# A change to a kernel

A Trainium2 kernel in Tile. Each change is traced through the code before it is run; then its result is given, and at the end why.

## The inputs

From the reference program:

~~~python
D_MODEL = 1024
BATCH = 1
SEQ = 512
DEPTH = 1
DEC_BATCH = 1
DEC_SEQ = 512
PAST_LEN = 128
N_HEADS = 16
N_KV_HEADS = 4
HEAD_DIM = 64
Q_PER_KV = N_HEADS // N_KV_HEADS
WINDOW = 128
BLOCK = 128
N_BUCKETS = 32
MAX_DISTANCE = 128
ATTN_Q = N_HEADS * HEAD_DIM
ATTN_KV = N_KV_HEADS * HEAD_DIM
NEG_INF = -1e30
SSM_WIDTH = D_MODEL
SSM_GROUP = 16
SSM_GROUPS = SSM_WIDTH // SSM_GROUP
SSM_STATE = 64
N_DIR = 2
DT_MIN = 0.001
DT_MAX = 0.1
D_FF = 4 * D_MODEL
EPS = 1e-6
IN_SPLITS = (ATTN_Q, ATTN_Q + ATTN_KV, ATTN_Q + 2 * ATTN_KV,
             ATTN_Q + 2 * ATTN_KV + SSM_WIDTH,
             ATTN_Q + 2 * ATTN_KV + SSM_WIDTH + D_MODEL)
IN_COLS = ATTN_Q + 2 * ATTN_KV + SSM_WIDTH + 2 * D_MODEL
kernel_name = "hybrid_s5_window_gqa_encoder"
_drawn_inputs = setup_inputs
def setup_inputs(seed: int = 0) -> dict:
    key = jax.random.key(seed)
    ks = jax.random.split(key, 24)
    nrm = jax.random.normal
    f32 = jnp.float32
    G, P, C = SSM_GROUPS, SSM_STATE, SSM_GROUP
    lam_im_base = jnp.broadcast_to(jnp.pi * jnp.arange(P, dtype=f32), (DEPTH, N_DIR, G, P))
    return {
        "x_prompt": nrm(ks[0], (BATCH, SEQ, D_MODEL), f32),
        "x_sample": nrm(ks[1], (DEC_BATCH, DEC_SEQ, D_MODEL), f32),
        "rel_table": 0.2 * nrm(ks[2], (N_BUCKETS, N_HEADS), f32),
        "ln1": 1.0 + 0.02 * nrm(ks[3], (DEPTH, D_MODEL), f32),
        "w_in": nrm(ks[4], (DEPTH, D_MODEL, IN_COLS), f32) * D_MODEL ** -0.5,
        "q_gain": 1.0 + 0.02 * nrm(ks[5], (DEPTH, HEAD_DIM), f32),
        "k_gain": 1.0 + 0.02 * nrm(ks[6], (DEPTH, HEAD_DIM), f32),
        "sink": 0.5 * nrm(ks[7], (DEPTH, N_HEADS), f32),
        "lam_re": -0.5 + 0.01 * nrm(ks[8], (DEPTH, N_DIR, G, P), f32),
        "lam_im": lam_im_base + 0.01 * nrm(ks[9], (DEPTH, N_DIR, G, P), f32),
        "log_dt": jax.random.uniform(ks[10], (DEPTH, N_DIR, G), f32,
                                     math.log(DT_MIN), math.log(DT_MAX)),
        "b_re": nrm(ks[11], (DEPTH, N_DIR, G, P, C), f32) * (2.0 * C) ** -0.5,
        "b_im": nrm(ks[12], (DEPTH, N_DIR, G, P, C), f32) * (2.0 * C) ** -0.5,
        "c_re": nrm(ks[13], (DEPTH, N_DIR, G, C, P), f32) * (2.0 * P) ** -0.5,
        "c_im": nrm(ks[14], (DEPTH, N_DIR, G, C, P), f32) * (2.0 * P) ** -0.5,
        "d_skip": nrm(ks[15], (DEPTH, SSM_WIDTH), f32),
        "w_glu": nrm(ks[16], (DEPTH, D_MODEL, D_MODEL), f32) * D_MODEL ** -0.5,
        "b_glu": 0.01 * nrm(ks[17], (DEPTH, D_MODEL), f32),
        "w_out": nrm(ks[18], (DEPTH, D_MODEL, D_MODEL), f32) * D_MODEL ** -0.5,
        "ln2": 1.0 + 0.02 * nrm(ks[19], (DEPTH, D_MODEL), f32),
        "w_up": nrm(ks[20], (DEPTH, D_MODEL, D_FF), f32) * D_MODEL ** -0.5,
        "w_down": nrm(ks[21], (DEPTH, D_FF, D_MODEL), f32) * D_FF ** -0.5,
    }
def setup_inputs(seed=0):
    import zlib
    import numpy as np
    out = dict(_drawn_inputs(seed))
    spreads = {}
    factors = {'rel_table': 4.861,
     'ln1': 8.0,
     'q_gain': 8.0,
     'k_gain': 8.0,
     'sink': 8.0,
     'lam_re': 64.0,
     'lam_im': 19.862,
     'log_dt': 160.856,
     'b_re': 38.84,
     'b_im': 39.208,
     'c_re': 37.603,
     'c_im': 39.056,
     'b_glu': 64.0,
     'ln2': 8.66}
    for name, (base, spread) in spreads.items():
        noise = np.random.default_rng([zlib.crc32(name.encode()), seed]).standard_normal(out[name].shape)
        drawn = base * np.exp(spread * noise) if base else spread * noise
        out[name] = __import__('jax').numpy.asarray(drawn.astype(out[name].dtype))
    for name, factor in factors.items():
        out[name] = (out[name] * factor).astype(out[name].dtype)
    return out
~~~

## The kernel

This version passes the check below. Parts that the changes do not touch are left out, as marked.

~~~python
import math
from contextlib import ExitStack
import numpy as np
import concourse.bass as bass
import concourse.tile as tile
from concourse import mybir
from concourse.masks import make_identity
from concourse._compat import with_exitstack
F32 = mybir.dt.float32
F32R = mybir.dt.float32r
I32 = mybir.dt.int32
AF = mybir.ActivationFunctionType
ALU = mybir.AluOpType
AX = mybir.AxisListType
P = 128
D = 1024
SEQ = 512
NTOK = 1024
NT = NTOK // P
KT = D // P
NSEQ = 2
HALF = 512
CB = 256
N_HEADS = 16
N_KV = 4
G = 4
# ... lines 27 to 29 left out
N_BUCKETS = 32
MAX_DISTANCE = 128
NEG_INF = -1e30
LINE = 512
GROUPS = 64
STATE = 64
CH = 16
T = 8
NCHUNK = SEQ // T
SB = 8
LATE = 3
SI = 4
SG = 4
SH = 2
# ... lines 44 to 50 left out
ROUND_MAGIC = 12582912.0
TWO_PI_1 = 6.28125
TWO_PI_2 = 0.0019350051879882812
TWO_PI_3 = 3.0199159819567e-07
@with_exitstack
def hybrid_layer(ctx, tc, x, xT, rel, onehot, ln1, w_qkv, w_ug, q_gain, k_gain, sink, lam_re, lam_im, log_dt,
                 b_re, b_im, c_re, c_im, d_skip, w_glu, b_glu, w_out, ln2, w_up, w_down, out):
    nc = tc.nc
    V, S, PE, GP, SP = nc.vector, nc.scalar, nc.tensor, nc.gpsimd, nc.sync
    DRAM, PSUM = bass.MemoryType.DRAM, bass.MemoryType.PSUM
    const = ctx.enter_context(tc.tile_pool(name="const", bufs=1))
    small = ctx.enter_context(tc.tile_pool(name="small", bufs=4))
    dram = ctx.enter_context(tc.tile_pool(name="dram", bufs=1, space=DRAM))
    front = ExitStack()
    ps_acc = front.enter_context(tc.tile_pool(name="ps_acc", bufs=3, space=PSUM))
    ps_s = front.enter_context(tc.tile_pool(name="ps_s", bufs=2, space=PSUM))
    ps_t = front.enter_context(tc.tile_pool(name="ps_t", bufs=2, space=PSUM))
    ps_o = front.enter_context(tc.tile_pool(name="ps_o", bufs=1, space=PSUM))
    opers = ExitStack()
    def acc():
        return ps_acc.tile([P, 512], F32, tag="acc", name="acc")
    def tps():
        return ps_t.tile([P, 512], F32, tag="tps", name="tps")
    def sps():
        return ps_s.tile([P, 512], F32, tag="sps", name="sps")
# ... lines 76 to 82 stand in the diff
    gs_scr = dram.tile([KT, P, NTOK], F32, name="gs_scr")
    mix_scr = dram.tile([KT, P, NTOK], F32, name="mix_scr")
    x1_scr = dram.tile([NTOK, D], F32, name="x1_scr")
    a_scr = dram.tile([7, P, NPAIR, HALF], F32, name="a_scr")
    rs_scr = dram.tile([NSEQ, N_HEADS, HALF], F32, name="rs_scr")
    line_one = dram.tile([N_HEADS, LINE], F32, name="line_one")
    line_scr = dram.tile([N_HEADS, P, LINE], F32, name="line_scr")
    ident = const.tile([P, P], F32, name="ident")
    make_identity(nc, ident)
# ... lines 92 to 96 left out
    nsink = const.tile([P, N_HEADS], F32, name="nsink")
    def load_column(src, sub):
        hi = cpool.tile([P, KT, P], F32R, tag="c_hi", name="c_hi")
        lo = cpool.tile([P, KT, P], F32R, tag="c_lo", name="c_lo")
        for i in range(2):
            sl = slice(i * KT // 2, (i + 1) * KT // 2)
            raw = cpool.tile([P, KT // 2, P], F32, tag="c_raw", name="c_raw")
            SP.dma_start(raw, src[:, sl, :])
            S.copy(hi[:, sl, :], raw)
            sub(lo[:, sl, :], raw, hi[:, sl, :].bitcast(F32))
        return hi, lo
    def mm3(ps, a, b, first, last):
        PE.matmul(ps, a[0], b[0], start=first, stop=False)
        PE.matmul(ps, a[0], b[1], start=False, stop=False)
        PE.matmul(ps, a[1], b[0], start=False, stop=last)
    def proj_T(w, m, act):
        ps = acc()
# ... lines 114 to 120 left out
    class Gate:
# ... lines 122 to 132 left out
        def multiply(self, n):
            for i in range(self.k, min(self.k + n, 6 * KT)):
# ... lines 135 to 137 left out
                PE.matmul(self.ps[s], self.w[p == 2][:, k, :], hT[s][p == 1][:, k, :],
                          start=i % (3 * KT) == 0, stop=i % (3 * KT) == 3 * KT - 1)
            self.k += n
        def evacuate(self, s):
            if s == 0:
                self.sg = evp.tile([P, NTOK], F32, tag="ev", name="sg")
            if self.kind == "ga":
                S.activation(self.sg[:, s * HALF:(s + 1) * HALF], self.ps[s], AF.Sigmoid)
            else:
                S.copy(self.sg.rearrange("p (t s k) -> p t s k", t=T, s=NSEQ)[:, :, s, :],
                       self.ps[s].rearrange("p (k t) -> p t k", t=T))
            if s == 1:
                S.dma_start((ga_scr if self.kind == "ga" else gs_scr)[self.c], self.sg)
        def whole(self):
            for i in range(2):
                self.load(i)()
            for s in range(NSEQ):
# ... lines 155 to 158 left out
    def u_store(c, up):
        for t in range(T):
            SP.dma_start(u_scr[t, :, c * 8:(c + 1) * 8].rearrange("c g k -> g c k"),
                         up[:, t].rearrange("p s k -> p (s k)"))
    hpool_cm = tc.tile_pool(name="hpool", bufs=1, side="right")
    hpool = hpool_cm.__enter__()
    hT = [[hpool.tile([P, KT, HALF], F32R, name=f"hT{s}_{i}") for i in range(2)] for s in range(NSEQ)]
    evp_cm = tc.tile_pool(name="evp", bufs=2)
    evp = evp_cm.__enter__()
    cpool_cm = tc.tile_pool(name="cpool", bufs=2)
# ... lines 169 to 182 stand in the diff
        lr, li, ldt = c64("lr"), c64("li"), c64("ldt")
        for d in range(2):
            S.dma_start(ldt[d * 64:(d + 1) * 64, :], log_dt[d:d + 1, :].to_broadcast([64, GROUPS]))
        S.dma_start(li, lam_im)
        S.dma_start(lr, lam_re)
        ln1_sb = xin.tile([P, KT], F32, name="ln1_sb", bufs=1)
        S.dma_start(ln1_sb, ln1)
        ones = xin.tile([P, P], F32, name="ones", bufs=1)
        V.memset(ones, 1.0)
        V.memset(lbt, 0.0)
        rows, columns, first_w = {}, {}, []
        def x_rows(s):
            for t in range(s * 4, s * 4 + 4):
                rows[t] = xin.tile([P, D], F32, tag="xt", name="xt", bufs=4)
                SP.dma_start(rows[t], x[t * P:(t + 1) * P, :])
        def x_columns(s):
            for k in range(KT):
# ... lines 200 to 205 stand in the diff
            first_w.append((raw, [xin.tile([P, KT, P], F32R, tag=tag, name=tag) for tag in ("uw_hi", "uw_lo")]))
        x_columns(0)
# ... lines 208 to 213 stand in the diff
        SP.dma_start(nsink, sink.to_broadcast([P, N_HEADS]))
        def exp_exact(dst, src):
            n, r, q = c64("ex_n"), c64("ex_r"), c64("ex_q")
            V.tensor_scalar(r, src, -87.0, 88.5, op0=ALU.max, op1=ALU.min)
            V.tensor_scalar(n, r, 1.0 / math.log(2.0), ROUND_MAGIC, op0=ALU.mult, op1=ALU.add)
            V.tensor_scalar_add(n, n, -ROUND_MAGIC)
            V.scalar_tensor_tensor(r, n, -LN2_HI, r, op0=ALU.mult, op1=ALU.add)
            V.scalar_tensor_tensor(r, n, -LN2_LO, r, op0=ALU.mult, op1=ALU.add)
            V.tensor_scalar(q, r, 1.0 / 5040.0, 1.0 / 720.0, op0=ALU.mult, op1=ALU.add)
            V.tensor_mul(q, q, r)
            for cf in (1.0 / 120.0, 1.0 / 24.0, 1.0 / 6.0, 0.5, 1.0):
                V.scalar_tensor_tensor(q, q, cf, r, op0=ALU.add, op1=ALU.mult)
            V.tensor_scalar_add(q, q, 1.0)
            bits = sc.tile([P, GROUPS], I32, tag="ex_i", name="ex_i")
            V.tensor_scalar(bits, n, 127.0, 8388608.0, op0=ALU.add, op1=ALU.mult)
            V.tensor_mul(dst, q, bits.bitcast(F32))
        dt, mag, ang, kk = c64("dt"), c64("mag"), c64("ang"), c64("kk")
        root, spread_ps = {}, {}
        def row_root(t):
            junk = xin.tile([P, D], F32, tag="rn_junk", name="rn_junk", bufs=1)
            ss = small.tile([P, 1], F32, tag="ss", name="ss")
            S.activation(junk, rows[t], AF.Square, scale=D ** -0.5, accum_out=ss)
# ... lines 236 to 247 stand in the diff
            hi, lo = [q[:, k, :] for q in hT[s]]
            S.copy(hi, xn)
            return lambda: V.tensor_sub(lo, xn, hi.bitcast(F32))
        def weight_half(raw, w, i):
            sl = slice(i * KT // 2, (i + 1) * KT // 2)
            S.copy(w[0][:, sl, :], raw)
            return lambda: V.tensor_sub(w[1][:, sl, :], raw, w[0][:, sl, :].bitcast(F32))
        second_w = [cpool.tile([P, KT, P], F32R, tag=tag, name=tag) for tag in ("c_hi", "c_lo")]
        second_raw = []
        for i in range(2):
            raw = cpool.tile([P, KT // 2, P], F32, tag="c_raw", name="c_raw")
            SP.dma_start(raw, w_ug[U_BLK + 2][:, i * KT // 2:(i + 1) * KT // 2, :])
            second_raw.append(raw)
        ups = [evp.tile([P, T, NSEQ, NCHUNK], F32, tag="ev", name="up") for c in range(2)]
# ... lines 262 to 285 stand in the diff
                for c in range(2):
                    out_ps[c, s] = acc()
                for k in range(KT):
# ... lines 289 to 299 stand in the diff
                        u_out(k - 1, 0, out_ps[k - 1, 0])
                    if s == 1 and k in (3, 5):
                        w_los.append(weight_half(second_raw[k // 2 - 1], second_w, k // 2 - 1))
                    for p in range(3):
                        for c in range(2):
                            PE.matmul(out_ps[c, s], first_w[c][1][p == 2][:, k, :], hT[s][p == 1][:, k, :],
# ... lines 306 to 311 stand in the diff
            for c in range(2):
                u_out(c, 1, out_ps[c, 1])
            V.tensor_mul(mag, lr, dt)
            exp_exact(mag, mag)
            pr = sc.tile([P, 9, GROUPS], F32, name="pr")
            pi = sc.tile([P, 9, GROUPS], F32, name="pi")
            V.memset(pr[:, 0, :], 1.0)
            V.memset(pi[:, 0, :], 0.0)
            V.tensor_mul(sh, sh, sh)
            V.tensor_scalar(sh, sh, -2.0, 1.0, op0=ALU.mult, op1=ALU.add)
            V.tensor_mul(pr[:, 1, :], mag, sh)
            V.tensor_mul(pi[:, 1, :], mag, sn)
            tm1, tm2 = [sc.tile([P, 4, GROUPS], F32, name=n) for n in ("tm1", "tm2")]
            for n in (1, 2, 4):
                a, b = slice(1, n + 1), slice(n + 1, 2 * n + 1)
                tr, ti = [t[:, n:n + 1, :].to_broadcast([P, n, GROUPS]) for t in (pr, pi)]
                t1, t2 = tm1[:, 0:n], tm2[:, 0:n]
                V.tensor_mul(t1, pr[:, a, :], tr)
                V.tensor_mul(t2, pi[:, a, :], ti)
                V.tensor_sub(pr[:, b, :], t1, t2)
                V.tensor_mul(t1, pr[:, a, :], ti)
                V.tensor_mul(t2, pi[:, a, :], tr)
                V.tensor_add(pi[:, b, :], t1, t2)
            V.tensor_scalar_add(nr, pr[:, 1, :], -1.0)
            V.tensor_mul(fr, nr, lr)
            V.tensor_mul(tn, pi[:, 1, :], li)
            V.tensor_add(fr, fr, tn)
            V.tensor_mul(fr, fr, den)
            V.tensor_mul(fi, pi[:, 1, :], lr)
# ... lines 341 to 352 stand in the diff
        V.tensor_scalar_mul(nsink, nsink, -1.0)
    hst_cm = tc.tile_pool(name="hst", bufs=1, side="right")
    hp = hst_cm.__enter__()
    if True:
        h = hp.tile([P, NCHUNK, 2, GROUPS, NSEQ], F32, name="h")
        GP.memset(h[:, 0], 0.0)
        a8r = hp.tile([P, 2, GROUPS, NSEQ], F32, name="a8r")
        a8i = hp.tile([P, 2, GROUPS, NSEQ], F32, name="a8i")
# ... lines 361 to 368 stand in the diff
            for s in range(NSEQ):
                ps = proj_T(w, 0, hT[s])
                S.copy(up[:, :, s, :], ps.rearrange("p (k t) -> p t k", t=T))
            u_store(c, up)
# ... lines 373 to 431 stand in the diff
                            PE.transpose(ps[:, i * P:(i + 1) * P],
                                         bpre[:, i // SH, gp * SH + i % SH].rearrange("p t c -> p (t c)"), ident)
                        S.copy(bm.rearrange("p r g n -> p (r g n)"), ps)
                        ps = sps()
# ... lines 436 to 476 stand in the diff
    def head_rms(ps, pool):
        psv = ps.rearrange("p (h d) -> p h d", h=G)
        sq = pool.tile([P, G, HD], F32, tag="sq", name="sq", bufs=1)
        S.activation(sq, psv, AF.Square, scale=HD ** -0.5)
        def power():
            ms = small.tile([P, G], F32, tag="ms", name="ms")
            V.reduce_sum(ms, sq, axis=AX.X)
            rq = small.tile([P, G], F32, tag="rq", name="rq")
            GP.tensor_scalar_add(ms, ms, EPS)
            GP.tensor_tensor(rq, ms, neg_half[:, 0:G], op=ALU.pow)
            return psv, rq
        return power
    class Block:
        def __init__(self, src, homes):
            self.src, self.homes, self.w = src, homes, []
        def piece(self, i):
# ... lines 493 to 496 left out
            sl = slice(i % 2 * 2, i % 2 * 2 + 2)
            raw = cpool.tile([P, 2, CB], F32, tag="c_raw", name="w_raw")
            SP.dma_start(raw, self.src[:, i * 2:i * 2 + 2, :])
            S.copy(hi[:, sl, :], raw)
            return lambda: V.tensor_sub(lo[:, sl, :], raw, hi[:, sl, :].bitcast(F32))
        def multiply(self, ps, act, col, i0, i1):
            for i in range(i0, min(i1, 3 * KT)):
                k, p = divmod(i, 3)
                PE.matmul(ps, act[p == 2][:, k, col:col + P], self.w[k // 4][p == 1][:, k % 4, :],
                          start=i == 0, stop=i == 3 * KT - 1)
    w_g, g_ps = {}, {}
    def column_parts(m, at_once=True):
        w = [cpool.tile([P, KT, P], F32R, tag=tag, name=tag) for tag in ("c_hi", "c_lo")]
        def part(i):
            sl = slice(i * KT // 2, (i + 1) * KT // 2)
# ... lines 512 to 517 left out
    class Column:
        def __init__(self, m):
            self.m, self.i, self.ps = m, 0, {}
        def multiply(self, n):
            for i in range(self.i, min(self.i + n, 6 * KT)):
# ... lines 523 to 525 left out
                PE.matmul(self.ps[s], w_g[self.m][p == 2][:, k, :], y_part(s, int(p == 1), k),
# ... lines 527 to 532 left out
    def y_part(s, part, k):
        return y_tiles[s][part][k // 4][:, k % 4, :]
    column = cpool, ("c_hi", "c_lo")
    knp_cm = tc.tile_pool(name="knp", bufs=1)
    knp = knp_cm.__enter__()
    kn = knp.tile([P, NT, N_KV, HD], F32, name="kn")
    w_k = Block(w_qkv[K_BLK], [(knp, ("x_hi", "x_lo")), column])
    w_v = Block(w_qkv[V_BLK], [column, (evp, ("ev", "ev"))])
    ordered = tc.manual_schedule(engines={mybir.EngineType.PE, mybir.EngineType.Activation, mybir.EngineType.DVE})
    with tc.tile_pool(name="ssmo", bufs=2) as sp:
        for i in range(1, NCHUNK - 1):
            tt = sp.tile([P, 2, 2, GROUPS, NSEQ], F32, tag="ysb", name="tt")
            t1, t2 = tt[:, 0], tt[:, 1]
            V.tensor_mul(t1, h[:, i], a8r)
            V.tensor_mul(t2, h[:, i, ::-1], a8i)
            V.tensor_add(t1, t1, h[:, i + 1])
            V.tensor_add(h[:, i + 1], t1, t2)
        NQ = GROUPS // SH
        states, loaded, outs = {}, {}, {}
        def tables_in(q):
            g0 = q * SH
            u_sb = sp.tile([P, SH, NSEQ * NCHUNK], F32, tag="u_sb", name="u_sb", bufs=5)
# ... lines 555 to 563 stand in the diff
            st = states[q] = sp.tile([P, 2, SH, NSEQ, NCHUNK], F32, tag="st", name="st", bufs=3)
            hv = h[:, :, :, g0:g0 + SH, :].rearrange("p k r g s -> p r (g s) k")
            sv = st.rearrange("p r g s k -> p r (g s) k")
            if q % 2 == 0:
                S.copy(sv[0:64], hv[0:64])
            else:
                V.tensor_copy(sv[0:64], hv[0:64])
            V.tensor_copy(sv[64:128], hv[64:128, :, :, ::-1])
        def read_out(q):
            u_sb, toep, ctab = loaded.pop(q)
            st = states.pop(q)
            ps = outs[q] = sps()
            for g in range(SH):
                o = ps[:, g * P:(g + 1) * P]
# ... lines 578 to 584 stand in the diff
                outs["y"] = sp.tile([P, SI, NSEQ * NCHUNK], F32, tag="ysb", name="ysb")
            ysb = outs["y"]
            S.activation(ysb[:, q % 2 * SH:(q % 2 + 1) * SH, :].rearrange("p g k -> p (g k)"),
                         outs.pop(q)[:, 0:SH * P], AF.Gelu_apprx_tanh)
            if q % 2:
                g0 = (q - 1) * SH
                S.dma_start(y_scr[:, :, g0:g0 + SI].rearrange("t c g k -> (t c) (g k)"), ysb.rearrange("p g k -> p (g k)"))
        work = []
        late = gates[-LATE:]
        for n, gate in enumerate(late):
            for s in range(NSEQ):
# ... lines 596 to 603 left out
        def key_end(t):
            power = head_rms(key_rows[t], knp)
            def scale():
                psv, rq = power()
                return lambda: V.tensor_mul(kn[:, t], psv, rq[:, :, None].to_broadcast([P, G, HD]))
            owed_k.append(scale)
# ... lines 610 to 651 left out
    vap_cm = tc.tile_pool(name="vap", bufs=1, reuse_waits="tile")
# ... lines 653 to 655 left out
    wyp_cm = tc.tile_pool(name="wyp", bufs=1, reuse_waits="tile")
    wyp = wyp_cm.__enter__()
    with tc.tile_pool(name="att", bufs=2, reuse_waits="tile") as ap:
# ... lines 659 to 684 left out
        class Tile:
# ... lines 686 to 714 left out
            def low(self):
                dst = self.dst[64:128]
                V.scalar_tensor_tensor(dst, self.ptv[64:128], gain_q[64:128], dst.bitcast(F32),
                                       op0=ALU.mult, op1=ALU.subtract)
        class Unit:
# ... lines 720 to 750 left out
            def low(self, i):
                pl = ap.tile([P, 512], F32R, tag="pl", name="pl")
                V.tensor_sub(pl, self.pt[i], self.hl[i][0].bitcast(F32))
                self.hl[i].append(pl)
            def value(self, i, part):
                if i == 0 and part == 0:
                    self.po = ps_o.tile([P, 512], F32, tag="po", name="po")
# ... lines 758 to 762 left out
            def add(self):
# ... lines 764 to 767 left out
        class Divide:
# ... lines 769 to 774 left out
            def turn(self):
# ... lines 776 to 781 left out
                self.fac = (ap.tile([P, 2, HALF], F32, tag="ya", name="fac") if self.last
                            else evp.tile([P, 2, HALF], F32, tag="ev", name="fac"))
                for e in range(2):
                    src = rs_scr[sq, j * G + e, :]
# ... lines 786 to 858 left out
        if True:
            rows = entry()
            for i, (j, sq) in enumerate(steps):
# ... lines 862 to 975 left out
                if i == len(steps) - 2:
                    hpool_cm.__exit__(None, None, None)
                    slot_a, slot_b = [opers.enter_context(tc.tile_pool(name=f"slot_{n}", bufs=1, side="right", reuse_waits="tile"))
# ... lines 979 to 1005 left out
    slot_c, slot_d = [opers.enter_context(tc.tile_pool(name=f"slot_{n}", bufs=1, side="right", reuse_waits="tile")) for n in "cd"]
    mixT = [slot(slot_c), slot(slot_d)]
    wb0_cm = tc.tile_pool(name="wb0", bufs=1, side="right", reuse_waits="tile")
# ... lines 1009 to 1014 left out
        raw = staging.pop() if staging else wb0.tile([P, 2, CB], F32, tag="w_raw", name="w_raw", bufs=2)
# ... lines 1016 to 1018 left out
    with tc.tile_pool(name="glu", bufs=2, reuse_waits="tile") as gpool:
        def gate_in(m):
            gs_ = evp.tile([P, T, NSEQ, NCHUNK], F32, tag="ev", name="gs")
# ... lines 1022 to 1032 left out
        def evacuate(m, s, ps):
            gs_, at = gated[m]
            gl = gpool.tile([P, T, NCHUNK], F32, tag="gl", name="gl", bufs=1)
# ... lines 1036 to 1066 left out
    rn2_cm = tc.tile_pool(name="rn2", bufs=1, side="right", reuse_waits="tile")
# ... lines 1068 to 1072 left out
    def put(dst, src, cs, at_once=True):
# ... lines 1074 to 1076 left out
    class Rows:
# ... lines 1078 to 1089 left out
        def half(self, b):
# ... lines 1091 to 1097 left out
            def add():
# ... lines 1099 to 1102 left out
            junk = ps_o.tile([P, HALF], F32, tag="po", name="junk")
# ... lines 1104 to 1114 left out
        def turn(self):
            self.xb = []
            for kq in range(2):
                ps = tps() if kq == 0 else sps()
                for i in range(4):
                    kk = kq * 4 + i
# ... lines 1121 to 1154 left out
    with tc.tile_pool(name="wout", bufs=1, reuse_waits="tile") as wb:
# ... lines 1156 to 1173 left out
        add = rows1[0].half(0)
# ... lines 1175 to 1180 left out
        add = rows1[0].half(1)
        rows0[3].turn()
        rows0[3].first_rows()
        for t in range(1, 4):
# ... lines 1185 to 1194 left out
            add = rows1[t].half(1)
# ... lines 1196 to 1204 left out
        first = [[(homes[r][:, 2 * i], homes[r][:, 2 * i + 1]) for i in range(2)] for r in range(2)]
        for i in range(2):
            first_parts(up_raws[0][:, i], first[0][i])()
    up1_cm = tc.tile_pool(name="up1", bufs=2, reuse_waits="tile")
    up1 = up1_cm.__enter__()
    def up_rows(r):
        raw = slot_b.tile([P, 4, 4, P], F32, tag=f"b{r % 2}", name="u_raw")
# ... lines 1212 to 1231 left out
    def parts(src, at_once=True):
# ... lines 1233 to 1278 left out
    ps_m = ctx.enter_context(tc.tile_pool(name="ps_m", bufs=8, space=PSUM, reuse_waits="tile"))
    def bank():
        return ps_m.tile([P, HALF], F32, tag="bank", name="bank")
    with tc.tile_pool(name="up", bufs=2, reuse_waits="tile") as fp:
# ... lines 1283 to 1338 left out
    with tc.tile_pool(name="down0", bufs=2, side="right", reuse_waits="tile") as d0, \
            tc.tile_pool(name="down", bufs=2, side="right", reuse_waits="tile") as dp, \
            tc.tile_pool(name="downb", bufs=1, side="right", reuse_waits="tile") as db, \
            tc.tile_pool(name="downc", bufs=1, reuse_waits="tile") as dc:
# ... lines 1343 to 1377 left out
        ps = product_d(1)
# ... lines 1379 to 1383 left out
        ps = product_d(5)
# ... lines 1385 to 1389 left out
        ps = product_d(6)
# ... lines 1391 to 1393 left out
        ps = product_d(3)
# ... lines 1395 to 1398 left out
        ps = product_d(7)
# ... lines 1400 to 1404 left out
        ps = product_d(2)
# ... lines 1406 to 1408 left out
        ps = product_d(4)
# ... lines 1410 to 1460 left out
def kernel(**inputs):
# ... lines 1462 to 1465 left out
    for name, a in layout(inputs).items():
        arrays[f"in_{name}_dram"] = a
        args.append(nc.dram_tensor(f"in_{name}_dram", a.shape, mybir.dt.from_np(a.dtype), kind="ExternalInput").ap())
# ... lines 1469 to 1474 left out
~~~

## The check

Each version is built for the chip and then run in the instruction-level simulator with its race detector on. The run must end, and the outputs must be finite and agree with the reference within bounds. A version can fail by a data race, a semaphore race, a deadlock, NaN or inf, wrong values, a read of memory that it has not written, or a refusal by the build. The simulator fills memory that was never written with NaN and refuses most reads of bytes that still belong to an earlier tile. Tile gives a tile its slot at its first write; tiles of one tag take their slots in the order in which the code first writes them, while other ready work may be reordered; a deadlock over slots is found when the kernel is built.

## Change 1, to the kernel above

~~~diff
--- before.py
+++ after.py
@@ -76,7 +76,7 @@
     u_scr = dram.tile([T, CH, GROUPS, NSEQ * NCHUNK], F32, name="u_scr")
     y_scr = dram.tile([T, CH, GROUPS, NSEQ * NCHUNK], F32, name="y_scr")
     y2_scr = dram.tile([GROUPS, CH, T, NSEQ * NCHUNK], F32, name="y2_scr")
-    ct_scr = dram.tile([P, GROUPS, 2, 9 * CH], F32, name="ct_scr")
+    ct_scr = dram.tile([P, GROUPS // SG, 2, SG, 9 * CH], F32, name="ct_scr")
     toep_scr = dram.tile([T, CH, GROUPS, T * CH], F32, name="toep_scr")
     lag_scr = dram.tile([CH, GROUPS, 15, CH], F32, name="lag_scr")
     ga_scr = dram.tile([KT, P, NTOK], F32, name="ga_scr")
@@ -169,14 +169,24 @@
     cpool = cpool_cm.__enter__()
     coef_cm = tc.tile_pool(name="coef", bufs=1)
     cf = coef_cm.__enter__()
-    er = cf.tile([P, 9, GROUPS], F32, name="er")
-    ei = cf.tile([P, 9, GROUPS], F32, name="ei")
-    br_p = cf.tile([P, T, GROUPS], F32, name="br_p")
-    bi_p = cf.tile([P, T, GROUPS], F32, name="bi_p")
+    e2 = cf.tile([P, 9, GROUPS // SG, 2, SG], F32, name="e2")
+    b2 = cf.tile([P, T, GROUPS // SG, 2, SG], F32, name="b2")
+    e_s = cf.tile([P, 9, GROUPS], F32, name="e_s")
+    b_s = cf.tile([P, T, GROUPS], F32, name="b_s")
     fr = cf.tile([P, GROUPS], F32, name="fr")
     fi = cf.tile([P, GROUPS], F32, name="fi")
     dd = cf.tile([48, GROUPS], F32, name="dd")
     lbt = cf.tile([P, 2, SB, 48], F32, name="lbt")
+    ssmb_cm = tc.tile_pool(name="ssmb", bufs=2)
+    ssmb = ssmb_cm.__enter__()
+    def b_and_c(c):
+        gs = slice(c * SB, (c + 1) * SB)
+        bx = ssmb.tile([P, 2, SB, CH], F32, tag="bx", name="bx")
+        cx = ssmb.tile([P, 2, SB, CH], F32, tag="cx", name="cx")
+        for i, (b_, c_) in enumerate(((b_re, c_re), (b_im, c_im))):
+            SP.dma_start(bx[:, i], b_[:, gs, :])
+            SP.dma_start(cx[:, i], c_[:, gs, :])
+        return bx, cx
     with tc.tile_pool(name="xin", bufs=2, reuse_waits="tile") as xin, tc.tile_pool(name="ssmc", bufs=1) as sc:
         def c64(name):
             return sc.tile([P, GROUPS], F32, tag=name, name=name)
@@ -200,6 +210,12 @@
                 columns[s, k] = xin.tile([P, HALF], F32, tag="xc", name="xc", bufs=10)
                 SP.dma_start(columns[s, k], xT[k, :, s * HALF:(s + 1) * HALF])
         x_rows(0)
+        rel_sb = xin.tile([N_BUCKETS + 1, N_HEADS], F32, name="rel_sb", bufs=1)
+        GP.memset(rel_sb, NEG_INF)
+        SP.dma_start(rel_sb[0:N_BUCKETS, :], rel)
+        oh_sb = xin.tile([N_BUCKETS + 1, LINE], F32, name="oh_sb", bufs=1)
+        SP.dma_start(oh_sb, onehot)
+        ln_sb = xin.tile([N_HEADS, LINE], F32, name="ln_sb", bufs=1)
         for c in range(2):
             raw = xin.tile([P, KT, P], F32, tag="uw_raw", name="uw_raw")
             SP.dma_start(raw, w_ug[U_BLK + c])
@@ -208,6 +224,7 @@
         x_rows(1)
         x_columns(1)
         SP.dma_start(dd[32:48, :], d_skip)
+        bc_tiles = {c: b_and_c(c) for c in range(2)}
         SP.dma_start(bglu_sb, b_glu)
         SP.dma_start(gain_q, q_gain)
         SP.dma_start(gain_k, k_gain)
@@ -236,12 +253,12 @@
             root[t] = small.tile([P, 1], F32, tag="rs", name="rs")
             GP.tensor_scalar_add(ss, ss, EPS)
             GP.tensor_tensor(root[t], ss, neg_half[:, 0:1], op=ALU.pow)
-        def spread(s):
-            ps = spread_ps[s] = sps()
-            for i in range(4):
-                dg = xin.tile([P, P], F32, tag="rs_diag", name="rs_diag", bufs=4)
-                V.tensor_scalar_mul(dg, ident, root[s * 4 + i])
-                PE.matmul(ps[:, i * P:(i + 1) * P], ones, dg, start=True, stop=True)
+        def spread(t):
+            if t % 4 == 0:
+                spread_ps[t // 4] = sps()
+            dg = xin.tile([P, P], F32, tag="rs_diag", name="rs_diag", bufs=4)
+            V.tensor_scalar_mul(dg, ident, root[t])
+            PE.matmul(spread_ps[t // 4][:, t % 4 * P:(t % 4 + 1) * P], ones, dg, start=True, stop=True)
         def scaled(s, k):
             xn = xin.tile([P, HALF], F32, tag="rn_xn", name="rn_xn", bufs=3)
             V.scalar_tensor_tensor(xn, columns[s, k], ln1_sb[:, k:k + 1], spread_ps[s], op0=ALU.mult, op1=ALU.mult)
@@ -262,24 +279,23 @@
         def u_out(c, s, ps):
             S.copy(ups[c][:, :, s, :], ps.rearrange("p (k t) -> p t k", t=T))
         with tc.manual_schedule(engines={mybir.EngineType.PE, mybir.EngineType.Activation, mybir.EngineType.DVE}):
+            ps = tps()
+            PE.matmul(ps[0:N_HEADS, :], rel_sb, oh_sb, start=True, stop=True)
             exp_exact(dt, ldt)
             den, nr, tn = c64("den"), c64("nr"), c64("tn")
+            for t in range(4):
+                row_root(t)
+                if t < 3:
+                    spread(t)
             V.tensor_mul(den, lr, lr)
             V.tensor_mul(tn, li, li)
             V.tensor_add(den, den, tn)
             V.reciprocal(den, den)
+            spread(3)
+            w_los = [weight_half(raw[:, i * KT // 2:(i + 1) * KT // 2, :], w, i) for raw, w in first_w for i in range(2)]
+            S.copy(ln_sb, ps[0:N_HEADS, :])
+            GP.dma_start(line_one, ln_sb)
             V.tensor_mul(ang, li, dt)
-            V.tensor_scalar(kk, ang, 1.0 / (2.0 * math.pi), ROUND_MAGIC, op0=ALU.mult, op1=ALU.add)
-            V.tensor_scalar_add(kk, kk, -ROUND_MAGIC)
-            for part in (TWO_PI_1, TWO_PI_2, TWO_PI_3):
-                V.scalar_tensor_tensor(ang, kk, -part, ang, op0=ALU.mult, op1=ALU.add)
-            V.tensor_scalar(ang, ang, -3.1415925, 3.1415925, op0=ALU.max, op1=ALU.min)
-            for t in range(4):
-                row_root(t)
-            w_los = [weight_half(raw[:, i * KT // 2:(i + 1) * KT // 2, :], w, i) for raw, w in first_w for i in range(2)]
-            w_los.pop(0)()
-            w_los.pop(0)()
-            spread(0)
             owed = [scaled(0, 0)]
             out_ps = {}
             for s in range(NSEQ):
@@ -289,11 +305,15 @@
                     if k + 1 < KT:
                         owed.append(scaled(s, k + 1))
                     elif s == 0:
-                        spread(1)
                         owed.append(scaled(1, 0))
                     if w_los:
                         w_los.pop(0)()
                     owed.pop(0)()
+                    if w_los and k == 0:
+                        w_los.pop(0)()
+                    if s == 0 and k == 5:
+                        for t in range(4, 8):
+                            spread(t)
                     if s == 0 and 1 <= k < 5:
                         row_root(3 + k)
                     if s == 1 and k in (1, 2):
@@ -306,6 +326,11 @@
                                       start=k + p == 0, stop=k == KT - 1 and p == 2)
             for fn in w_los:
                 fn()
+            V.tensor_scalar(kk, ang, 1.0 / (2.0 * math.pi), ROUND_MAGIC, op0=ALU.mult, op1=ALU.add)
+            V.tensor_scalar_add(kk, kk, -ROUND_MAGIC)
+            for part in (TWO_PI_1, TWO_PI_2, TWO_PI_3):
+                V.scalar_tensor_tensor(ang, kk, -part, ang, op0=ALU.mult, op1=ALU.add)
+            V.tensor_scalar(ang, ang, -3.1415925, 3.1415925, op0=ALU.max, op1=ALU.min)
             sn, sh = c64("sn"), c64("sh")
             S.activation(sn, ang, AF.Sin)
             S.activation(sh, ang, AF.Sin, scale=0.5)
@@ -341,12 +366,16 @@
             V.tensor_mul(tn, nr, li)
             V.tensor_sub(fi, fi, tn)
             V.tensor_mul(fi, fi, den)
-            for src, e_t, b_t in ((pr, er, br_p), (pi, ei, bi_p)):
-                S.copy(e_t[0:64, 0:8, :], src[0:64, 1:9, :])
-                S.copy(e_t[64:128, 0:8, :], src[64:128, 8:0:-1, :])
-                S.copy(e_t[:, 8, :], src[:, 0, :])
-                S.copy(b_t[0:64, :, :], src[0:64, 7::-1, :])
-                S.copy(b_t[64:128, :, :], src[64:128, 0:8, :])
+            for pl, src in ((1, pr), (0, pi)):
+                sv = src.rearrange("p n (q g) -> p n q g", g=SG)
+                S.copy(e2[0:64, 0:8, :, pl], sv[0:64, 1:9])
+                S.copy(e2[64:128, 0:8, :, pl], sv[64:128, 8:0:-1])
+                S.copy(e2[:, 8, :, pl], sv[:, 0])
+                S.copy(b2[0:64, :, :, pl], sv[0:64, 7::-1])
+                S.copy(b2[64:128, :, :, pl], sv[64:128, 0:8])
+            ev, bv = [q.rearrange("p n q r g -> p (n q) r g") for q in (e2, b2)]
+            V.tensor_sub(e_s.rearrange("p n (q g) -> p (n q) g", g=SG), ev[:, :, 1], ev[:, :, 0])
+            V.tensor_add(b_s.rearrange("p n (q g) -> p (n q) g", g=SG), bv[:, :, 1], bv[:, :, 0])
         for c in range(2):
             u_store(c, ups[c])
         V.tensor_scalar_mul(gain_q, gain_q, HD ** -0.5)
@@ -361,8 +390,9 @@
         for ri in range(2):
             for s in range(NSEQ):
                 for half, n in ((slice(0, 64), 7), (slice(64, 128), 0)):
-                    S.copy(a8r[half, ri, :, s], er[half, n, :])
-                    S.activation(a8i[half, ri, :, s], ei[half, n, :], AF.Copy, scale=-1.0 if ri == 0 else 1.0)
+                    S.copy(a8r[half, ri, :, s].rearrange("p (q g) -> p q g", g=SG), e2[half, n, :, 1])
+                    S.activation(a8i[half, ri, :, s].rearrange("p (q g) -> p q g", g=SG), e2[half, n, :, 0], AF.Copy,
+                                 scale=-1.0 if ri == 0 else 1.0)
         def u_column(c):
             w = second_w if c == 2 else load_column(w_ug[U_BLK + c], V.tensor_sub)
             up = evp.tile([P, T, NSEQ, NCHUNK], F32, tag="ev", name="up")
@@ -373,59 +403,73 @@
         with tc.tile_pool(name="ssmt", bufs=2) as sp:
             def tables(c):
                 gs = slice(c * SB, (c + 1) * SB)
-                bx = sp.tile([P, 3, SB, CH], F32, tag="bx", name="bx")
-                cx = sp.tile([P, 3, SB, CH], F32, tag="cx", name="cx")
-                SP.dma_start(bx[:, 1], b_re[:, gs, :])
-                SP.dma_start(bx[:, 2], b_im[:, gs, :])
-                SP.dma_start(cx[:, 0], c_re[:, gs, :])
-                SP.dma_start(cx[:, 1], c_im[:, gs, :])
-                bb = sp.tile([P, 3, SB, CH], F32, tag="bb", name="bb", bufs=1)
+                bx, cx = bc_tiles.pop(c)
+                if c + 2 < KT:
+                    bc_tiles[c + 2] = b_and_c(c + 2)
+                bb = sp.tile([P, 2, SB, CH], F32, tag="bb", name="bb", bufs=1)
                 tw = sp.tile([P, 2, SB, CH], F32, tag="tb", name="tw", bufs=1)
-                V.tensor_scalar_mul(bx[:, 0], bx[:, 2], -1.0)
-                V.tensor_mul(tw, bx[:, 0:2], fi[:, None, gs, None].to_broadcast([P, 2, SB, CH]))
-                V.tensor_mul(bb[:, 1:3], bx[:, 1:3], fr[:, None, gs, None].to_broadcast([P, 2, SB, CH]))
-                V.tensor_add(bb[:, 1:3], bb[:, 1:3], tw)
-                V.tensor_scalar_mul(bb[:, 0], bb[:, 2], -1.0)
-                V.tensor_scalar_mul(cx[:, 1], cx[:, 1], -1.0)
-                V.tensor_scalar_mul(cx[:, 2], cx[:, 0], -1.0)
-                S.copy(lbt[0:64, :, :, 0:16], bb[0:64, 1:3])
-                S.copy(lbt[64:128, :, :, 16:32], bb[64:128, 1:3])
-                S.copy(lbt[:, :, :, 32:48], bb[:, 1:3])
-                ks = sp.tile([48, SB, 9, CH], F32, tag="ks", name="ks", bufs=1)
+                bk, ck = [sp.tile([P, SB // SG, 2, SG, CH], F32, tag=n, name=n, bufs=1) for n in ("bk", "ck")]
+                V.tensor_mul(tw, bx[:, ::-1], fi[:, None, gs, None].to_broadcast([P, 2, SB, CH]))
+                V.tensor_mul(bb, bx, fr[:, None, gs, None].to_broadcast([P, 2, SB, CH]))
+                V.tensor_sub(bb[:, 0], bb[:, 0], tw[:, 0])
+                V.tensor_add(bb[:, 1], bb[:, 1], tw[:, 1])
+                for dst, src in ((bk, bb), (ck, cx)):
+                    re, im = [src[:, i].rearrange("p (q g) c -> p q (g c)", g=SG) for i in range(2)]
+                    d0, d1 = [dst[:, :, i].rearrange("p q g c -> p q (g c)") for i in range(2)]
+                    if src is bb:
+                        V.scalar_tensor_tensor(d0, re, -1.0, im, op0=ALU.mult, op1=ALU.subtract)
+                        V.tensor_sub(d1, im, re)
+                    else:
+                        V.tensor_sub(d0, re, im)
+                        V.scalar_tensor_tensor(d1, re, -1.0, im, op0=ALU.mult, op1=ALU.subtract)
+                S.copy(lbt[0:64, :, :, 0:16], bb[0:64])
+                S.copy(lbt[64:128, :, :, 16:32], bb[64:128])
+                S.copy(lbt[:, :, :, 32:48], bb)
                 for q in range(SB // SG):
                     g0 = c * SB + q * SG
                     ql = slice(q * SG, (q + 1) * SG)
-                    def bc_pow(t, n):
-                        return (t[:, 0:n, g0:g0 + SG].rearrange("p n g -> p g n")[:, :, :, None]
-                                .to_broadcast([P, SG, n, CH]))
-                    def bc_ch(t, n):
-                        return t[:, ql, None, :].to_broadcast([P, SG, n, CH])
+                    def complex_table(out, powers, total, planes, first, n):
+                        V.tensor_mul(out.rearrange("p r g n c -> p (r g) n c"),
+                                     powers[:, 0:n, g0 // SG].rearrange("p n r g -> p (r g) n")[:, :, :, None]
+                                     .to_broadcast([P, 2 * SG, n, CH]),
+                                     planes[:, q].rearrange("p r g c -> p (r g) c")[:, :, None, :]
+                                     .to_broadcast([P, 2 * SG, n, CH]))
+                        tb = sp.tile([P, SG, 9, CH], F32, tag="tb", name="tb", bufs=1)
+                        V.tensor_mul(tb[:, :, 0:n, :],
+                                     total[:, 0:n, g0:g0 + SG].rearrange("p n g -> p g n")[:, :, :, None]
+                                     .to_broadcast([P, SG, n, CH]),
+                                     first[:, ql, None, :].to_broadcast([P, SG, n, CH]))
+                        ov = out.rearrange("p r g n c -> p r g (n c)")
+                        tv = tb[:, :, 0:n, :].rearrange("p g n c -> p g (n c)")
+                        V.tensor_add(ov, ov, tv[:, None].to_broadcast([P, 2, SG, n * CH]))
                     bpre = sp.tile([P, 2, SG, T, CH], F32, tag="bpre", name="bpre", bufs=1)
-                    for ri in range(2):
-                        tb = sp.tile([P, SG, 9, CH], F32, tag="tb", name="tb", bufs=1)
-                        V.tensor_mul(bpre[:, ri], bc_pow(br_p, T), bc_ch(bb[:, 1 + ri], T))
-                        V.tensor_mul(tb[:, :, 0:T, :], bc_pow(bi_p, T), bc_ch(bb[:, ri], T))
-                        V.tensor_add(bpre[:, ri], bpre[:, ri], tb[:, :, 0:T, :])
-                    ctab = sp.tile([P, SG, 2, 9, CH], F32, tag="ctab", name="ctab")
-                    for ri in range(2):
-                        tb = sp.tile([P, SG, 9, CH], F32, tag="tb", name="tb", bufs=1)
-                        V.tensor_mul(ctab[:, :, ri], bc_pow(er, 9), bc_ch(cx[:, ri], 9))
-                        V.tensor_mul(tb, bc_pow(ei, 9), bc_ch(cx[:, 1 + ri], 9))
-                        V.tensor_add(ctab[:, :, ri], ctab[:, :, ri], tb)
-                    SP.dma_start(ct_scr[:, g0:g0 + SG].rearrange("p g r n -> p (g r n)"),
-                                 ctab.rearrange("p g r n c -> p (g r n c)"))
+                    complex_table(bpre, b2, b_s, bk, bb[:, 0], T)
+                    ctab = sp.tile([P, 2, SG, 9, CH], F32, tag="ctab", name="ctab")
+                    complex_table(ctab, e2, e_s, ck, cx[:, 0], 9)
+                    SP.dma_start(ct_scr[:, g0 // SG].rearrange("p r g n -> p (r g n)"),
+                                 ctab.rearrange("p r g n c -> p (r g n c)"))
+                    ks = sp.tile([48, SG, 9, CH], F32, tag="ks", name="ks", bufs=1)
                     for gp in range(SG // SH):
-                        ps = sps()
+                        ps = ps_o.tile([P, 512], F32, tag="po", name="lag")
                         for g in range(SH):
                             for ri in range(2):
                                 PE.matmul(ps[0:48, g * 144:(g + 1) * 144], lbt[:, ri, q * SG + gp * SH + g, :],
-                                          ctab[:, gp * SH + g, ri].rearrange("p n c -> p (n c)"),
+                                          ctab[:, ri, gp * SH + g].rearrange("p n c -> p (n c)"),
                                           start=ri == 0, stop=ri == 1)
-                        gk = q * SG + gp * SH
+                        gk = gp * SH
                         S.copy(ks[:, gk:gk + SH].rearrange("p g n c -> p (g n c)"), ps[0:48, 0:SH * 144])
-                    u_sb = sp.tile([P, SI, NSEQ * NCHUNK], F32, tag="u_sb", name="u_sb")
-                    SP.dma_start(u_sb, u_scr[:, :, g0:g0 + SI].rearrange("t c g k -> (t c) g k"))
+                    dg = sp.tile([48, SG, CH], F32, tag="dg", name="dg", bufs=1)
+                    GP.tensor_tensor(dg[32:48], dd[32:48, g0:g0 + SG, None].to_broadcast([16, SG, CH]),
+                                     ident[32:48, None, 32:48].to_broadcast([16, SG, CH]), op=ALU.mult)
+                    GP.tensor_tensor(ks[32:48, :, 8, :], ks[32:48, :, 8, :], dg[32:48], op=ALU.add)
+                    gl = slice(g0, g0 + SG)
+                    SP.dma_start(lag_scr[:, gl, 8:15, :], ks[0:16, :, 0:7, :])
+                    SP.dma_start(lag_scr[:, gl, 0:7, :], ks[16:32, :, 1:8, :])
+                    SP.dma_start(lag_scr[:, gl, 7, :], ks[32:48, :, 8, :])
                     for gp in range(SG // SH):
+                        u_sb = sp.tile([P, SH, NSEQ * NCHUNK], F32, tag="u_sb", name="u_sb")
+                        gu = g0 + gp * SH
+                        SP.dma_start(u_sb, u_scr[:, :, gu:gu + SH].rearrange("t c g k -> (t c) g k"))
                         bm = sp.tile([P, 2, SH, P], F32, tag="bm", name="bm")
                         ps = tps()
                         for i in range(4):
@@ -436,41 +480,25 @@
                         for ri in range(2):
                             for g in range(SH):
                                 i = ri * SH + g
-                                PE.matmul(ps[:, i * P:(i + 1) * P], bm[:, ri, g, :], u_sb[:, gp * SH + g, :],
+                                PE.matmul(ps[:, i * P:(i + 1) * P], bm[:, ri, g, :], u_sb[:, g, :],
                                           start=True, stop=True)
                         pv = ps.rearrange("p (r j k) -> p r j k", r=2, k=NCHUNK)
                         gh = g0 + gp * SH
                         hv = h[:, :, :, gh:gh + SH, :].rearrange("p k r g s -> p r (g s) k")
                         S.copy(hv[0:64, :, :, 1:NCHUNK], pv[0:64, :, :, 0:NCHUNK - 1])
                         S.copy(hv[64:128, :, :, 1:NCHUNK], pv[64:128, :, :, NCHUNK - 1:0:-1])
-                dg = sp.tile([48, SB, CH], F32, tag="dg", name="dg", bufs=1)
-                V.tensor_mul(dg[32:48], dd[32:48, gs, None].to_broadcast([16, SB, CH]),
-                             ident[32:48, None, 32:48].to_broadcast([16, SB, CH]))
-                V.tensor_add(ks[32:48, :, 8, :], ks[32:48, :, 8, :], dg[32:48])
-                SP.dma_start(lag_scr[:, gs, 8:15, :], ks[0:16, :, 0:7, :])
-                SP.dma_start(lag_scr[:, gs, 0:7, :], ks[16:32, :, 1:8, :])
-                SP.dma_start(lag_scr[:, gs, 7, :], ks[32:48, :, 8, :])
             u_column(2)
             u_column(3)
             for c in range(KT):
                 tables(c)
                 if c in (0, 2, 4, 5):
                     u_column({0: 4, 2: 5, 4: 6, 5: 7}[c])
+        ssmb_cm.__exit__(None, None, None)
         coef_cm.__exit__(None, None, None)
         gates = [Gate(c, kind) for kind in ("ga", "gs") for c in range(KT)]
         for i, gate in enumerate(gates[:-LATE]):
             gate.whole()
             if i == 1:
-                rel_sb = evp.tile([N_BUCKETS + 1, N_HEADS], F32, tag="ev", name="rel_sb")
-                GP.memset(rel_sb, NEG_INF)
-                SP.dma_start(rel_sb[0:N_BUCKETS, :], rel)
-                oh_sb = evp.tile([N_BUCKETS + 1, LINE], F32, tag="ev", name="oh_sb")
-                SP.dma_start(oh_sb, onehot)
-                ps = tps()
-                PE.matmul(ps[0:N_HEADS, :], rel_sb, oh_sb, start=True, stop=True)
-                ln_sb = evp.tile([N_HEADS, LINE], F32, tag="ev", name="ln_sb")
-                S.copy(ln_sb, ps[0:N_HEADS, :])
-                GP.dma_start(line_one, ln_sb)
                 GP.dma_start(line_scr, line_one[:, None, :].to_broadcast([N_HEADS, P, LINE]))
         for t in range(T):
             GP.dma_start(toep_scr[t], lag_scr[:, :, 7 - t:15 - t, :].rearrange("c g l n -> c g (l n)"))
@@ -555,9 +583,8 @@
             SP.dma_start(u_sb, u_scr[:, :, g0:g0 + SH].rearrange("t c g k -> (t c) g k"))
             toep = sp.tile([P, SH, T * CH], F32, tag="toep", name="toep", bufs=5)
             SP.dma_start(toep, toep_scr[:, :, g0:g0 + SH].rearrange("t c g n -> (t c) g n"))
-            ctab = sp.tile([P, SH, 2, 9 * CH], F32, tag="ctab", name="ctab_in", bufs=5)
-            SP.dma_start(ctab.rearrange("p g r n -> p (g r n)"),
-                         ct_scr[:, g0:g0 + SH].rearrange("p g r n -> p (g r n)"))
+            ctab = sp.tile([P, 2, SH, 9 * CH], F32, tag="ctab", name="ctab_in", bufs=5)
+            SP.dma_start(ctab, ct_scr[:, q // 2, :, q % 2 * SH:(q % 2 + 1) * SH, :])
             loaded[q] = u_sb, toep, ctab
         def turn_states(q):
             g0 = q * SH
@@ -578,7 +605,7 @@
                 gi = g
                 PE.matmul(o, toep[:, gi, :], u_sb[:, gi, :], start=True, stop=False)
                 for ri in range(2):
-                    PE.matmul(o, ctab[:, gi, ri, 0:T * CH], st[:, ri, g].rearrange("p s k -> p (s k)"),
+                    PE.matmul(o, ctab[:, ri, gi, 0:T * CH], st[:, ri, g].rearrange("p s k -> p (s k)"),
                               start=False, stop=ri == 1)
         def gelu(q):
             if q % 2 == 0:
~~~

### Trace

1. The diff, hunk by hunk.
 - `ct_scr` becomes `[P, 16, 2, 4, 144]`.
 - Pool `cf`: `er/ei/br_p/bi_p` give way to `e2/b2/e_s/b_s`. New pool `ssmb` (tags `bx`, `cx`, two slots) and `b_and_c`.
 - `rel_sb/oh_sb/ln_sb` move from `evp` to `xin`; `bc_tiles` are loaded early.
 - `spread` takes one row tile `t` instead of a sequence; PSUM tag `sps`.
 - The first scheduled section gets a `tps()` matmul and a new order. The two `w_los.pop(0)()` before the loop go.
 - The loop over `k` gets a second pop at `k == 0`, and `spread(4..7)` at `k == 5`.
 - Range reduction of `ang` moves behind the loop.
 - `e2/b2/e_s/b_s` are filled; `a8r/a8i` read `e2`.
 - `tables(c)`: three-product complex tables, `ks` per four groups, lag products in `ps_o`, `dg` on GpSimd, `u_sb` per two groups.
 - `ssmb` exits; the old `rel_sb` block goes. `tables_in` and `read_out` use the new plane order.

2. The table algebra. `for pl, src in ((1, pr), (0, pi))` puts imaginary powers in plane 0 and real ones in plane 1. For `bpre`, `bk` is d0 = -re-im, d1 = im-re, and `b_s` = br+bi. Then out0 = bi(-re-im)+(br+bi)re = br·re - bi·im, and out1 = br(im-re)+(br+bi)re = br·im + bi·re. Both match the old sums. For `ctab`, d0 = re-im, d1 = -re-im, `e_s` = er-ei: out0 = er·re - ei·im and out1 = -er·im - ei·re, which equal the old ones with `cx[:, 1]` negated. `bb` from `bx[:, ::-1]` gives re·fr - im·fi and im·fr + re·fi, as before.

3. Is the scratch layout read as written? `tables` writes block `g0 // SG`, in order r, g, n. `tables_in` reads `q // 2` and groups `q % 2 * SH`. For q=0 that is block 0, groups 0-1; for q=17, block 8, groups 2-3, i.e. 34-35 = 17·2; for q=31, block 15, groups 2-3. `read_out` indexes `ctab[:, ri, gi, ...]` accordingly. The indices agree.

4. The row statistics. `root` shares tag `rs` with four slots. `row_root(0..3)` fills them; `spread(0..3)` reads all four before the loop. `row_root(3 + k)` for k=1..4 writes roots 4..7, and `spread(4..7)` follows at k=5, after root 7 at k=4. `scaled(1, 0)` reads `spread_ps[1]` at k=7. `spread_ps[0]` and `[1]` take the two `sps` slots. No read here precedes its write.

5. The bias line. `GP.memset(rel_sb, NEG_INF)` and the two DMAs stand before the matmul; `S.copy(ln_sb, ps[0:N_HEADS, :])` comes before any other binding of `ps` in that scope. The matmul reads SBUF operands and writes 512 fp32 columns, one bank. The DMA to `line_one` precedes the later broadcast to `line_scr`, both through tracked tiles.

6. The low weight halves. The list is built by `for raw, w in first_w for i in range(2)`, so its order is (c0,h0), (c0,h1), (c1,h0), (c1,h1). `weight_half` runs `S.copy(w[0]...)` at once, so every high half exists. The low half `w[1]` is written only when the returned lambda is called. The old code called two before the loop, and at k=0 the third, (c1,h0). Are three still called before the products of k=0?

7. Trip s=0, k=0 by hand. `owed.append(scaled(0, 1))`; `if w_los: w_los.pop(0)()` writes (c0,h0); `owed.pop(0)()` writes the low activation for k=0; `if w_los and k == 0: w_los.pop(0)()` writes (c0,h1). The remaining conditions do not pop: `k == 5`, `1 <= k < 5`, and `s == 1`. Two low halves of column 0 are written and none of column 1.
 Then `for p in range(3): for c in range(2)` reads `first_w[c][1][p == 2][:, k, :]`. At p=2, c=1 this is `uw_lo` of column 1, plane 0. Its writer is the third list entry, called at k=1. The fourth is called at k=2.

8. Could another writer or line cover it? The pairs are created once as `uw_hi`, `uw_lo` tiles in `xin`, by default two slots each, so column 1 does not share column 0's tile. Hunk `@@ -262,24` covers lines 262 to 285, lines 286-288 are printed, and hunk `@@ -289,11` covers 289 to 299, so the whole path up to this matmul is visible. Nothing else writes that low tile. Could scheduling pull the write forward? PE and DVE are in the `manual_schedule` set, and the read is traced before the write, so the write can only be a later access that waits for the read. The matmul has no producer for its operand and would take bytes never written for this tile.

9. Remaining places. `b_s` and `e_s` are filled before `xin` closes and are read only in `tables`. `bc_tiles.pop(c)` always finds its entry: 0 and 1 early, then c+2 each trip up to 7. `ssmb` exits before `coef`, the reverse of entry. `dg` and the diagonal add run on GpSimd with SBUF operands only; `ps_o` is copied out by ScalarE, which the Trainium skill's PSUM page allows. `ang` is reduced before `S.activation(sn, ang, AF.Sin)`, after its product `li * dt`, and `li` stays unchanged. The SBUF total cannot be formed, since most pool sizes are left out; `cf` grows by 4,352 bytes and `ssmt` loses its `bx/cx` tags.

10. Weighing. The algebra, the layout and the moved statistics hold. The pop count does not: removing two calls and adding one leaves the k=0, c=1, p=2 matmul reading the low half of column 1 one trip before its only writer. It happens on every schedule and early in the kernel. A tile gets its slot at its first write, so this read concerns memory that this tile has never written. The simulator's NaN fill or the build's own objection could name it otherwise, but a read of unwritten memory is the first-met failure.

Verdict before the run: it reads memory that it has not written, or goes out of bounds (chance of passing: 4 in 100).

### Result

The version read memory that it had not written, or went out of bounds.

~~~text
RuntimeError: Attempt to read data for sbuf tensor uw_lo_166 (id: 41) accessed memory that's uninitialized
~~~

## Trying a fix

Steps 6 to 8 found it. The message's `uw_lo_166` (id 41) is most likely column 1's low weight tile: the products at s=0, k=0, p=2, c=1 read it after two pops, and `(c1,h0)` is third in `w_los`. The repair can write both columns' first halves with those two pops.

~~~diff
--- before.py
+++ after.py
@@ -293,5 +293,5 @@
             V.reciprocal(den, den)
             spread(3)
-            w_los = [weight_half(raw[:, i * KT // 2:(i + 1) * KT // 2, :], w, i) for raw, w in first_w for i in range(2)]
+            w_los = [weight_half(raw[:, i * KT // 2:(i + 1) * KT // 2, :], w, i) for i in range(2) for raw, w in first_w]
             S.copy(ln_sb, ps[0:N_HEADS, :])
             GP.dma_start(line_one, ln_sb)
~~~

The two pops at k=0 now write (c0,h0) and (c1,h0), which serve k=0 to 3. The pops at k=1 and k=2 write both second halves, first needed at k=4. Tile counts and space stay the same, and each tag's tiles keep their order of first write. The early stop left the rest unrun, so a later slip in the tables, the moved statistics or a left-out part could still show; the printed algebra and indices agree, which makes a pass likely. Chance of passing: 90 in 100.

The patched version passed the check.

The run confirms that the order of the calls was the fault, and no later fault shows; the version was not run on a chip. The patch cures it without more tiles and keeps the change whole. It also moves one thing in ScalarE's fixed order: column 0's second high half now stands behind column 1's first and so behind the load of column 1. No other printed place needs mending.

## Why change 1 failed

The rule that decides the case is that each SBUF operand of a matmul needs its writer earlier in traced order. It comes from the code and from the message. A call deferred in a list counts only from where it is popped. In the kernel before, the third pop fell at k=0, just ahead of the products, and protected column 1. A chip would multiply leftover SBUF bytes, so it would be harmed.

The trace in hindsight. The forecast before the first run was right. Step 7 decided it, with the list order from step 6. Recounted: roots 4 to 7 are ready at k=4, before `spread(4..7)` at k=5; q=17 maps to block 8, groups 34-35; the four power tables in `cf` grow from 8,704 to 13,056 bytes per partition, 4,352 more. The pass of the patched version bears out, in the simulator, the table algebra, the scratch layout and the bias line in steps 2, 3 and 5, and the moved statistics of step 4. Step 9 left the SBUF total open because pool sizes are left out; the build accepted the patched version, which has the same tiles.

To carry over. When calls that drain a list of deferred writes are removed or moved, list the entries in the order in which they are drained and check, for each trip, that every plane the matmuls read has had its entry called.
